# Hybrid SSM and latent-attention layer step with a seven-product squared-ReLU MLP

A Trainium2 kernel in Tile, and a series of changes to it. Each change is traced through the code, then its result is given.

The kernel runs one layer step over 1088 tokens: input projections, a state-space branch and an attention branch, their normed output projection, and an MLP. The projection matmuls run on high and low float32r halves with three products each, into PSUM tiles that `act` and `dve` evacuate. The MLP forms each block product from seven products in the order `SEQ = "XYXYXZX"`; `w_stream` yields the weight operands, `up_sums` spills block sums to the DRAM tiles `rd`, and `t_stream` loads them back for the down projection into `q4`. Generators in `live`, stepped by `pump`, interleave norms and the final scaling with the matmuls. Tile orders conflicting accesses from the order in which the code makes them, and tags such as `rq`, `wo`, `wr`, `pg` and `a` share a fixed number of slots.

## The inputs

The reference program's inputs, by name, type and shape:

~~~text
x_prompt: float32 [1, 1024, 1024]
x_sample: float32 [1, 64, 1024]
cache_kv_latent: float32 [1, 1, 512, 256]
cache_k_rope: float32 [1, 1, 512, 32]
state_ssm_re: float32 [1, 1, 32, 64]
state_ssm_im: float32 [1, 1, 32, 64]
g_mix: float32 [1, 1024]
w_in: float32 [1, 1024, 1568]
g_q_a: float32 [1, 768]
w_q_up: float32 [1, 768, 768]
g_kv_a: float32 [1, 256]
w_kv_up: float32 [1, 256, 1024]
a_re: float32 [1, 32, 64]
a_im: float32 [1, 32, 64]
log_step: float32 [1, 32]
b_re: float32 [1, 32, 64, 16]
b_im: float32 [1, 32, 64, 16]
c_re: float32 [1, 32, 16, 64]
c_im: float32 [1, 32, 16, 64]
d_skip: float32 [1, 512]
w_glu: float32 [1, 512, 512]
g_attn_out: float32 [1, 512]
g_ssm_out: float32 [1, 512]
w_out: float32 [1, 1024, 1024]
g_mlp: float32 [1, 1024]
w_up: float32 [1, 1024, 4096]
w_down: float32 [1, 4096, 1024]
g_final: float32 [1024]
~~~

## The kernel

This version passes the check below. Parts that the changes do not touch are left out, as marked.

~~~python
import math
from contextlib import ExitStack
import numpy as np
import concourse.bass as bass
import concourse.tile as tile
from concourse import mybir
from concourse._compat import with_exitstack
F32 = mybir.dt.float32
F32R = mybir.dt.float32r
I32 = mybir.dt.int32
AF = mybir.ActivationFunctionType
ALU = mybir.AluOpType
PSUM = bass.MemoryType.PSUM
NT = 1088
NP = 1024
NPAGE = 15
NW = 2
CH = [(0, 384), (384, 384), (768, 320)]
EPS = 1e-6
SCALE = 96.0 ** -0.5
MAGIC = 12582912.0
TWO_PI = 2.0 * math.pi
@with_exitstack
def tile_hybrid_step(ctx: ExitStack, tc: tile.TileContext, I: dict, O: dict):
    nc = tc.nc
    act, dve, pool, pe = nc.scalar, nc.vector, nc.gpsimd, nc.tensor
    const = ctx.enter_context(tc.tile_pool(name="const", bufs=1))
    pages = ctx.enter_context(tc.tile_pool(name="pages", bufs=NPAGE))
    pp_ = ExitStack()
    psum = pp_.enter_context(tc.tile_pool(name="psum", bufs=4, space=PSUM))
    def pg(shape, name, dt=F32):
        return pages.tile(shape, dt, tag="pg", name=name)
    ps1 = psum
    def psb(name):
        return ps1.tile([128, 512], F32, tag="b", name=name)
    def psa(name):
        return ps1.tile([128, 2, 512], F32, tag="a", name=name, bufs=2)
    def lo_sub(eng, out, src, hi):
        eng.tensor_tensor(out, src, hi, op=ALU.subtract)
    def f(ap):
        return ap.bitcast(F32)
    ident = const.tile([128, 128], F32, name="ident")
    gains = const.tile([128, 40], F32, name="gains")
# ... lines 44 to 46 left out
    ones = const.tile([128, 1], F32, name="ones")
    pool.memset(ones, 1.0)
    hpi = const.tile([128, 1], F32, name="hpi")
    act.activation(hpi, ones, AF.Copy, scale=math.pi / 2)
    kr = const.tile([128, 9, 32], F32, name="kr")
    rs = const.tile([128, 9, 8], F32, name="rs")
    negm = const.tile([128, 9, 8], F32, name="negm")
    qsc = const.tile([128, 9], F32, name="qsc")
    qsn = const.tile([128, 9], F32, name="qsn")
    def tok_tiles(c0, n):
        return [(i, min(128, NT - 128 * i)) for i in range(c0 // 128, (c0 + n + 127) // 128)]
    def col_sums(ps, sq, c0, n, base=0):
        for i, m in tok_tiles(c0, n):
            pe.matmul(ps[:m, i:i + 1], lhsT=sq[:, 128 * i - base:128 * i - base + m], rhs=ones, start=True, stop=True)
    def rsqrt_col(out, ps, dim, tmp, pre=None, eps=EPS):
        v, t = tmp
        if pre is None:
            dve.tensor_scalar(v, ps, 1.0 / dim, eps, op0=ALU.mult, op1=ALU.add)
        else:
            dve.scalar_tensor_tensor(v, ps, 1.0 / dim, pre, op0=ALU.mult, op1=ALU.mult)
            dve.tensor_scalar(v, v, EPS, None, op0=ALU.add)
        act.activation(out, v, AF.Sqrt)
        dve.reciprocal(out, out)
        dve.tensor_tensor(t, out, out, op=ALU.mult)
        dve.scalar_tensor_tensor(t, t, -0.5, v, op0=ALU.mult, op1=ALU.mult)
        dve.scalar_tensor_tensor(out, t, 1.5, out, op0=ALU.add, op1=ALU.mult)
    def rows_from(dst, col, c0, n, name):
        ps = psb(name)
        for i, m in tok_tiles(c0, n):
            pe.transpose(ps[:, 128 * i - c0:128 * i - c0 + m], col[:m, i:i + 1].to_broadcast([m, 128]), ident[:m, :m])
        act.copy(dst, ps[:, :n])
    def split_w(raw, w, src, he, le):
        hi, lo = w[:, 0], w[:, 1]
        nc.sync.dma_start(raw, src)
        if he == "a":
            act.copy(hi, raw)
        else:
            dve.tensor_copy(hi, raw)
        lo_sub(dve if le == "d" else pool, lo, raw, f(hi))
    pa = ExitStack()
    ph1 = pa.enter_context(tc.tile_pool(name="ph1", bufs=1))
    pt_ = ExitStack()
    ph1t = pt_.enter_context(tc.tile_pool(name="ph1t", bufs=1))
    ps_ = ExitStack()
    phs = ps_.enter_context(tc.tile_pool(name="phs", bufs=1, side="right"))
    def st(shape, name, dt=F32):
        return ph1.tile(shape, dt, tag="st", name=name, bufs=4)
    def raw1(shape, name):
        return ph1.tile(shape, F32, tag="raw", name=name, bufs=2)
    def load_split(src, ncol, name, he="a", le="d"):
        w = ph1.tile([128, 2, ncol], F32R, tag="w", name=name, bufs=NW)
        split_w(raw1([128, ncol], name + "r"), w, src, he, le)
        return w[:, 0], w[:, 1]
    kcs = ph1t.tile([128, 9, 2, 16], F32, name="kcs")
    rcol = ph1.tile([128, 10], F32, name="rcol")
    rc2 = ph1.tile([128, 10], F32, name="rc2")
    ctmp = [ph1.tile([128, 10], F32, name=f"ctmp{j}") for j in range(2)]
# ... lines 104 to 116 left out
    def wu_load(half, k):
        wr = st([128, 4, 272], f"wur{half}{k}")
        nc.sync.dma_start(wr, I["w_u"][4 * k:4 * k + 4, :, 272 * half:272 * half + 272].rearrange("k p c -> p k c"))
        return lambda: wu_split(half, k, wr)
    def wu_split(half, k, wr):
        w = pg([128, 2, 4, 272], f"wu{half}{k}", F32R)
        act.copy(w[:, 0], wr)
        lo_sub(dve, w[:, 1], wr, f(w[:, 0]))
        wu_pg[half].append(w)
    def u_evac(half, i, ps):
# ... lines 127 to 142 left out
        tk = ph1t.tile([128, 4, 16], F32, name=f"tk{i}", tag="tk", bufs=2)
# ... lines 144 to 149 left out
    sq_q = const.tile([128, NT], F32, name="sq_q", tag="sqc")
    cq = [None] * 3
    def cq_evac(mt, ci, ps):
        c0, n = CH[ci]
        act.activation(cq[mt // 2][:, mt % 2, c0:c0 + n], ps[:, :n], AF.Copy, scale=g_q[:, mt:mt + 1])
        if mt == 0:
            act.activation(sq_q[:, c0:c0 + n], ps[:, :n], AF.Square)
        else:
            s_ = ph1t.tile([128, 384], F32, name=f"sqq{mt}_{ci}", tag="sqt", bufs=2)
            act.activation(s_[:, :n], ps[:, :n], AF.Square)
            pool.tensor_tensor(sq_q[:, c0:c0 + n], sq_q[:, c0:c0 + n], s_[:, :n], op=ALU.add)
    def mm_x1(ps, w, c0, n, kt):
        lh, ll = w[0][:, 128 * kt:128 * kt + 128], w[1][:, 128 * kt:128 * kt + 128]
        rh, rl = xh[kt // 2][:, kt % 2, c0:c0 + n], xl[kt // 2][:, kt % 2, c0:c0 + n]
        pe.matmul(ps[:, :n], lhsT=lh, rhs=rh, start=(kt == 0), stop=False)
        pe.matmul(ps[:, :n], lhsT=lh, rhs=rl, start=False, stop=False)
        pe.matmul(ps[:, :n], lhsT=ll, rhs=rh, start=False, stop=(kt == 7))
    U = [None, None]
    a0, a1 = psa("pq0"), psa("pq1")
    acc = [a0[:, 0], a0[:, 1], psb("pq0b")]
    NF = 4
# ... lines 171 to 174 left out
    def square(kt):
        xr = xws[kt // 2][:, kt % 2]
        if kt == 0:
            act.activation(sqacc, xr, AF.Square)
        else:
            sq = st([128, NT], f"sq{kt}")
            act.activation(sq, xr, AF.Square)
            (dve if kt % 2 else pool).tensor_tensor(sqacc, sqacc, sq, op=ALU.add)
    xws = []
    for kt in range(8):
# ... lines 185 to 192 left out
        if kt == 0:
            w = ph1.tile([128, 2, 1024], F32R, tag="w", name="wa0", bufs=NW)
# ... lines 195 to 215 left out
    xs_ = ph1.tile([128, 2, 8, 128], F32R, tag="w", name="xs_", bufs=NW)
# ... lines 217 to 237 left out
    WP = 3
# ... lines 239 to 245 left out
    EO = '2301'
# ... lines 247 to 256 left out
    sp = phs.tile([128, 608], F32, name="sp")
# ... lines 258 to 264 left out
    iot = phs.tile([128, 272], F32, name="iot")
    nc.sync.dma_start(iot, I["iot"])
    fins = ph1t.tile([128, 2, 16, 2, 2], F32, name="fins")
    Wraw = [phs.tile([128, 2, 4, 32], F32, name=f"Wraw{j}") for j in range(2)]
    Hraw = [phs.tile([128, 2, 5, 32], F32, name=f"Hraw{j}") for j in range(2)]
    Tm = [phs.tile([128, 2, 128], F32R, name=f"Tm{j}") for j in range(2)]
    cnt = [0]
    def small(tag=None):
        cnt[0] += 1
        return phs.tile([128, 16], F32, name=f"sm{cnt[0]}", tag=tag or f"sm{cnt[0]}")
    def tt(out, a, b, op):
        dve.tensor_tensor(out, a, b, op=op)
    def ts2(out, a, s1, s2, o1, o2):
        dve.tensor_scalar(out, a, s1, s2, op0=o1, op1=o2)
    def stt(out, a, s, b, o1, o2):
        dve.scalar_tensor_tensor(out, a, s, b, op0=o1, op1=o2)
    def exp_small(y):
# ... lines 282 to 292 left out
        ei = phs.tile([128, 16], I32, name=f"ei{cnt[0]}", tag="ei")
        dve.tensor_copy(ei, f2)
        stt(e2, q, 1.0, ei.bitcast(F32), ALU.add, ALU.mult)
        return e2
    def round_(out, a, scale=None):
        if scale is None:
            ts2(out, a, MAGIC, MAGIC, ALU.add, ALU.subtract)
        else:
            ts2(out, a, scale, MAGIC, ALU.mult, ALU.add)
            dve.tensor_scalar(out, out, MAGIC, None, op0=ALU.subtract)
# ... lines 303 to 320 left out
    pw = ph1t.tile([128, 4, 16, 5], F32, name="pw")
    pwr = phs.tile([128, 3, 16, 4], F32, name="pwr")
# ... lines 323 to 328 left out
    def cmul(orr, oi, a, b, c, d):
        tt(t1, a, c, ALU.mult)
        tt(t2, b, d, ALU.mult)
        tt(t3, t1, t2, ALU.subtract)
        tt(t1, a, d, ALU.mult)
        tt(t2, b, c, ALU.mult)
        tt(oi, t1, t2, ALU.add)
        dve.tensor_copy(orr, t3)
    P = lambda k: (pw[:, 0, :, k], pw[:, 1, :, k])
# ... lines 338 to 368 left out
    Bb = phs.tile([128, 2, 16, 16], F32, name="Bb")
# ... lines 370 to 383 left out
    AB = 'x'
    def ssm_pair(p):
        Wr, Hr, T = Wraw[p % 2], Hraw[p % 2], Tm[p % 2]
        Up = U[p // 8][:, p % 8]
        pr = phs.tile([128, 4, 5, 16], F32, name=f"pr{p}", tag="pr")
# ... lines 389 to 423 left out
        tab = phs.tile([128, 2, 272], F32, name=f"tab{p}", tag="tab")
        wk = st([128, 2, 2, 272], f"wk{p}")
        A, B = wk[:, 0], wk[:, 1]
# ... lines 427 to 438 left out
        V = psa(f"V{p}")
# ... lines 440 to 469 left out
        Y = psb(f"Y{p}")
# ... lines 471 to 481 left out
    def ssm_done(n):
        return ssm_next[0] >= n and not any(p < n for p, _ in ssm_live)
# ... lines 484 to 498 left out
    rx2 = ph1.tile([128, 10], F32, name="rx2")
    rc3 = ph1.tile([128, 10], F32, name="rc3")
    def stats_q():
        psq = psb("psq")
        col_sums(psq, sq_q, 0, NT)
        dve.tensor_tensor(rx2, rcol, rcol, op=ALU.mult)
        for q, c in ((slice(0, 128), slice(0, 8)), (slice(0, 64), slice(8, 9))):
            rsqrt_col(rc2[q, c], psq[q, c], 768, [t[q, c] for t in ctmp], rx2[q, c])
            dve.tensor_tensor(rc2[q, c], rc2[q, c], rcol[q, c], op=ALU.mult)
        for out, s_ in ((qsc, SCALE), (qsn, -SCALE)):
            dve.tensor_scalar(out, rc2[:, 0:9], s_, None, op0=ALU.mult)
# ... lines 510 to 522 left out
    SPM = 7
    def split_cq(kt):
        if kt % 2 == 0:
            cqh[kt // 2] = pg([128, 2, NT], f"cqh{kt}", F32R)
            cql[kt // 2] = pg([128, 2, NT], f"cql{kt}", F32R)
        src = cq[kt // 2][:, kt % 2]
        act.copy(cqh[kt // 2][:, kt % 2], src)
        lo_sub(pool if str(kt) in '5' else dve, cql[kt // 2][:, kt % 2], src, f(cqh[kt // 2][:, kt % 2]))
# ... lines 531 to 567 left out
    def mm_q(ps, w, c0, n, kt):
        lh, ll = w[0][:, 128 * kt:128 * kt + 128], w[1][:, 128 * kt:128 * kt + 128]
        rh, rl = cqh[kt // 2][:, kt % 2, c0:c0 + n], cql[kt // 2][:, kt % 2, c0:c0 + n]
        pe.matmul(ps[:, :n], lhsT=lh, rhs=rh, start=(kt == 0), stop=False)
        pe.matmul(ps[:, :n], lhsT=lh, rhs=rl, start=False, stop=False)
        pe.matmul(ps[:, :n], lhsT=ll, rhs=rh, start=False, stop=(kt == 5))
    def stats_kv():
        pskv = psb("pskv")
        for ci, (c0, n) in enumerate(CH):
            s2 = ph1t.tile([128, 384], F32, name=f"s2{ci}", tag="sqt", bufs=2)
            s3 = ph1t.tile([128, 384], F32, name=f"s3{ci}", tag="sqt", bufs=2)
# ... lines 579 to 585 left out
    def latent(ci):
        c0, n = CH[ci]
        skv = ph1t.tile([128, 384], F32, name=f"skv{ci}", tag="sqt", bufs=2)
# ... lines 589 to 596 left out
    LM = 2
    EV = 2
    def evac(out, ps):
        n_ev[0] += 1
        if n_ev[0] % EV:
            act.copy(out, ps)
        else:
            dve.tensor_copy(out, ps)
    yT = [None, None]
    YO = [8, 0, 1, 2, 3, 4, 5, 6, 7]
    def y_out(j):
        yT[j] = pg([128, 2, NT], f"yT{j}")
        for i in YO:
            yk = ph1t.tile([128, 8, 32], F32, name=f"yk{j}_{i}", tag="sqt", bufs=2)
            if i < 8:
                dve.transpose(yk, U[j][:, :, 32 * i:32 * i + 32])
            else:
                us = ph1t.tile([128, 8, 32], F32, name=f"uso{j}", tag="sqt", bufs=2)
# ... lines 615 to 632 left out
    YE = 2
# ... lines 634 to 667 left out
    QK = st([128, 1088], "QK", F32R)
# ... lines 669 to 687 left out
    def rotated_sample(ta):
# ... lines 689 to 691 left out
        X = raw1([64, 256], "qrx")
# ... lines 693 to 708 left out
    vn = ph1.tile([64, 4, 2, 128], F32R, name="vn")
    clr = raw1([128, 2, 512], "clr")
    nc.sync.dma_start(clr, I["cl"])
    def mm_kv(o, ops, k):
        (lh, ll), (rh, rl) = ops
        pe.matmul(o, lhsT=lh, rhs=rh, start=(k == 0), stop=False)
        pe.matmul(o, lhsT=lh, rhs=rl, start=False, stop=False)
        pe.matmul(o, lhsT=ll, rhs=rh, start=False, stop=(k == 1))
    def w_kv(kt, mt):
        col = 256 * mt + 128 * kt
        return wkh[:, col:col + 128], wkl[:, col:col + 128]
    def w_vv(kt):
        return wvh[:, 512 * kt:512 * kt + 512], wvl[:, 512 * kt:512 * kt + 512]
# ... lines 722 to 734 left out
    fo = ph1t.tile([128, 2, 16, 2], F32, name="fo", tag="sqt", bufs=2)
    ft = ph1t.tile([128, 4, 16, 2], F32, name="ft", tag="sqt", bufs=2)
# ... lines 737 to 750 left out
    phq = pq_.enter_context(tc.tile_pool(name="phq", bufs=1, side="right"))
    kT_h = phq.tile([128, 2, NP], F32R, name="kT_h")
    kT_l = phq.tile([128, 2, NP], F32R, name="kT_l")
    mrow = phq.tile([1, 256], F32R, name="mrow")
# ... lines 755 to 792 left out
    def split_v(v, ps):
        z = ps.rearrange("p (k c) -> p k c", k=4)
        act.copy(v[:, :, 0], z)
        lo_sub(dve, v[:, :, 1], z, f(v[:, :, 0]))
    kp = [pg([128, 2, NT], f"kp{j}") for j in range(2)]
    SQ = st([128, 4, 128], "SQ", F32R)
    kn = [SQ[:, :, 64 * r:64 * r + 64] for r in range(2)]
    qsd = const.tile([128, 2, 4, 128], F32R, name="qsd", tag="sqc")
# ... lines 801 to 806 left out
    def new_values():
        for j in range(2):
            vp[j] = pg([128, 8, 256], f"vp{j}")
        for i in range(8):
            values_new(i)
            yield
    aS = const.tile([128, 4, 64], F32, name="aS")
    def head_rows(h):
        if h % 2 == 0:
            return slice(0, 64), 64, slice(0, 96)
        return slice(64, 128), 32, slice(0, 128)
    def load_v(src, nj, name, h, rows=128, dst=None, j0=0):
        if VHP and rows == 128 and nj == 8:
            (pool if VHP == 1 else dve).tensor_copy(dst[:rows, j0:j0 + nj, 0:64], src)
        else:
            act.copy(dst[:rows, j0:j0 + nj, 0:64], src)
        lo_sub(pool, dst[:rows, j0:j0 + nj, 64:128], src, f(dst[:rows, j0:j0 + nj, 0:64]))
    staged = {}
    NMP = 0; STP = 1; VHP = 2
# ... lines 826 to 855 left out
    KR = QK[:, 0:576].rearrange("p (a c) -> p a c", a=2)
    QR = QK[:, 576:1088].rearrange("p (h c) -> p h c", h=8)
    act.copy(KR[0:64], ckr)
    lo_sub(dve, KR[64:96], ckr[0:32], f(KR[0:32]))
    def sample_pair(mt):
        S = psa(f"Ss{mt}")
# ... lines 862 to 880 left out
        PT = [st([128, 5, 128], f"PTs{x}{mt}", F32R) for x in "hl"]
# ... lines 882 to 900 left out
        o = ph1.tile([128, 128], F32, name=f"os{mt}", tag="os", bufs=2)
# ... lines 902 to 910 left out
    HW = 0; HN = 2; H0 = 8
    H1 = 1; NV = 1; RK = 2; FT = 2
    def hpump():
        nonlocal h, wait
        if h < 4 and len(heads) < HN and wait <= 0:
            heads.append([sample_pair(h), 0])
            h, wait = h + 1, HW
# ... lines 918 to 927 left out
    def others_y():
        return [g for g in others if g[0] == 1]
    def direct(h):
        rn = head_rows(h)[0]
        for z, (hi, lo) in ((qn[0], (qT_h[h], qT_l[h])), (kp[0], (kT_h[:, h], kT_l[:, h]))):
            act.copy(hi[rn], z[rn, 0, 0:NP])
            lo_sub(dve if h == 0 else pool, lo[rn], z[rn, 0, 0:NP], f(hi[rn]))
    def rope_queries(h):
        _, r0, _ = head_rows(h)
        for dst, s in ((qT_h, qrh), (qT_l, qrl)):
            for k in range(2):
                nc.sync.dma_start(f(dst[h % 2][r0 + 16 * k:r0 + 16 * k + 16]), f(s[16 * h:16 * h + 16, k, 0:NP]))
    qT_h, qT_l = [None, None], [None, None]
    def early_queries():
        pt_.close()
        phr = pr_.enter_context(tc.tile_pool(name="phr", bufs=1, side="right"))
        qT_h[0] = phr.tile([128, NP], F32R, name="qT_h0")
        qT_l[0] = phr.tile([128, NP], F32R, name="qT_l0")
        early_q.append(1)
        rope_queries(0)
        direct(0)
# ... lines 949 to 957 left out
    vc = [pg([128, 2, 4, 2, 128], "vc0", F32R), ph1.tile([128, 2, 4, 2, 128], F32R, name="vc1", tag="w", bufs=NW)]
# ... lines 959 to 994 left out
    ph2 = pb.enter_context(tc.tile_pool(name="ph2", bufs=1))
    aT = [pg([128, 2, NT], "aT0"), None]
    early = {}
    ORD = [0, 1, 6, 7, 2, 3, 4, 5]
    SB = []
    items = [(h, i) for h in range(8) for i in ORD]
    NBS = [max(ORD[2 * j + 1], ORD[2 * j + 5]) + 1 for j in range(2)]
    def p2(shape, dt, name, tag, bufs):
        if tag in early:
            return early.pop(tag)
        return ph2.tile(shape, dt, name=name, tag=tag, bufs=bufs)
# ... lines 1006 to 1008 left out
    for z, x in ((qT_h, "h"), (qT_l, "l")):
        z[1] = ph2.tile([128, NP], F32R, name=f"qT_{x}1")
# ... lines 1011 to 1025 left out
    def scores(h, i):
        _, _, rk = head_rows(h)
        b = h % 2
        W = 128 * (i + 1)
        S = psb(f"S{h}_{i}")[:, None, :] if i in SB else psa(f"S{h}_{i}")
# ... lines 1031 to 1071 left out
    rinv = const.tile([128, 8, 8], F32, name="rinv")
    sq_a = const.tile([128, NT], F32, name="sq_a", tag="sqc")
    def squares(kt, c0, n):
        a = aT[kt // 2][:, kt % 2, c0:c0 + n]
        if kt == 0:
            act.activation(sq_a[:, c0:c0 + n], a, AF.Square)
        else:
            t = p2([128, 512], F32, f"sa{kt}_{c0}", "ri", 2)
            act.activation(t[:, :n], a, AF.Square)
            pool.tensor_tensor(sq_a[:, c0:c0 + n], sq_a[:, c0:c0 + n], t[:, :n], op=ALU.add)
# ... lines 1082 to 1096 left out
    def sample_out(j):
        act.copy(aT[j][:, :, 1024:1088], aS[:, 2 * j:2 * j + 2])
        for k in range(2):
            squares(2 * j + k, 1024, 64)
# ... lines 1101 to 1103 left out
    LAG = 3
# ... lines 1105 to 1140 left out
    GS, GM = 48, 1
    for n, (h, i) in enumerate(items):
# ... lines 1143 to 1152 left out
        if n > GS and n % GM == 0:
            next(gl, None)
        Pt, ex = scores(h, i)
        pend.append((h, i, Pt))
        if len(pend) > LAG:
            back(n)
            flush()
# ... lines 1160 to 1165 left out
    pb.close()
    pr_.close()
    pq_.close()
    pc = ExitStack()
    ph3 = pc.enter_context(tc.tile_pool(name="ph3", bufs=1))
    def rq(shape, name, dt=F32):
        return ph3.tile(shape, dt, name=name, tag="rq", bufs=6)
    def t384(name):
        return rq([128, 512], name)
    def wr8(shape, name, dt=F32):
        return ph3.tile(shape, dt, name=name, tag="wr", bufs=2)
    def wo4(shape, name, dt=F32):
        return ph3.tile(shape, dt, name=name, tag="wo", bufs=6)
    def load3(src, name, kind, he="a", le="p"):
        w = pg([128, 2, 1024], name, F32R) if kind == "p" else wr8([128, 2, 1024], name, F32R)
        split_w(wo4([128, 1024], name + "r"), w, src, he, le)
        return w
    cth = [ph3.tile([128, 9], F32, name=f"cth{j}") for j in range(3)]
    sq_s = rq([128, NT], "sq_s")
    def col_rsqrt(ps, dim, eps=EPS):
        for m, c in ((128, slice(0, 8)), (64, slice(8, 9))):
            rsqrt_col(cth[0][:m, c], ps[:m, c], dim, [t[:m, c] for t in cth[1:]], eps=eps)
    def glu(mt):
        w = glu_in[mt // 2][2]
        for ci, (c0, n) in enumerate(CH):
            ps = psb(f"pg{mt}_{ci}")
            for kt in range(4):
                col = 512 * (mt % 2) + 128 * kt
                lh, ll = w[:, 0, col:col + 128], w[:, 1, col:col + 128]
                rh, rl = (glu_in[kt // 2][x][:, kt % 2, c0:c0 + n] for x in range(2))
                pe.matmul(ps[:, :n], lhsT=lh, rhs=rh, start=(kt == 0), stop=False)
                pe.matmul(ps[:, :n], lhsT=lh, rhs=rl, start=False, stop=False)
                pe.matmul(ps[:, :n], lhsT=ll, rhs=rh, start=False, stop=(kt == 3))
            sg = t384(f"sg{mt}_{ci}")
            act.activation(sg[:, :n], ps[:, :n], AF.Tanh, scale=0.5)
            y_ = yT[mt // 2][:, mt % 2, c0:c0 + n]
            stt(y_, sg[:, :n], 1.0, y_, ALU.add, ALU.mult)
            if mt == 0:
                act.activation(sq_s[:, c0:c0 + n], y_, AF.Square)
            else:
                s_ = t384(f"ss{mt}_{ci}")
                act.activation(s_[:, :n], y_, AF.Square)
                pool.tensor_tensor(sq_s[:, c0:c0 + n], sq_s[:, c0:c0 + n], s_[:, :n], op=ALU.add)
    NHE = dict(pra='2', prs='x')
    NLE = dict(pra='012', prs='13')
    def normed(src, gain, rows, hi, lo, name):
        for ci, (c0, n) in enumerate(CH):
            rows_from(rows[:, c0:c0 + n], cth[0], c0, n, f"{name}{ci}")
            yield
        for ci, (c0, n) in enumerate(CH):
            for kt in range(4):
                z = src[kt // 2][:, kt % 2, c0:c0 + n]
                stt(z, z, gain[:, kt:kt + 1], rows[:, c0:c0 + n], ALU.mult, ALU.mult)
                hh_ = hi[kt // 2][:, kt % 2, c0:c0 + n]
                if str(kt) in NHE[name]:
                    dve.tensor_copy(hh_, z)
                else:
                    act.copy(hh_, z)
                lo_sub(pool if str(kt) in NLE[name] else dve, lo[kt // 2][:, kt % 2, c0:c0 + n], z, f(hh_))
            yield
    WHE, WLE = '02', '2357'
    def wo_load(kt):
        w = load3(I["w_out"][kt], f"wo{kt}", "ppwwpppp"[kt], "d" if str(kt) in WHE else "a", "p" if str(kt) in WLE else "d")
        return w[:, 0], w[:, 1]
    wo = [wo_load(kt) for kt in range(4)]
    glu(0)
    psn = psb("psn_a")
# ... lines 1233 to 1238 left out
    for _ in range(3):
        next(na)
    NH, NC = NT // 2, NT // 4
    hp = [[pg([128, 8, NC], f"hp{c}{t}") for t in range(2)] for c in range(2)]
    for c in range(2):
        for t in range(2):
            c0 = NH * t + NC * c
            nc.sync.dma_start(hp[c][t], I["x"][:, :, c0:c0 + NC].rearrange("k p c -> p k c"))
    glu(2)
    next(na)
    glu(3)
    for _ in na:
        pass
    sh = [pg([128, 2, NT], f"sh{j}", F32R) for j in range(2)]
    sl = [pg([128, 2, NT], f"sl{j}", F32R) for j in range(2)]
    pp_.close()
    psum = ctx.enter_context(tc.tile_pool(name="psum2", bufs=4, space=PSUM))
    dram = ctx.enter_context(tc.tile_pool(name="spill", bufs=1, space=bass.MemoryType.DRAM))
    def psa(name):
        return psum.tile([128, 2, 512], F32, tag="a", name=name)
    def psb(name):
        return psa(name)[:, 0]
    def rows_from(dst, col, c0, n, name):
        ps = psb(name)
        for i, m in tok_tiles(c0, n):
            pe.transpose(ps[:, 128 * i - c0:128 * i - c0 + m], col[:m, i:i + 1].to_broadcast([m, 128]), ident[:m, :m])
        act.copy(dst, ps[:, :n])
    live = []
    def pump(n=1):
        for _ in range(n):
            for g in list(live):
                try:
                    next(g)
                except StopIteration:
                    live.remove(g)
    def wo_part(w, zh, zl_, c, t, mp):
# ... lines 1275 to 1285 left out
        dve.tensor_tensor(o, ps[:, :, :NC], o, op=ALU.add)
        pump()
    def ssm_norm():
        psn = psb("psn_s")
        col_sums(psn, sq_s, 0, NT)
        col_rsqrt(psn, 512, 4 * EPS)
        yield
        yield
        yield from normed(yT, g_ss, sq_s, sh, sl, "prs")
        wo2.extend(wo_load(4 + kt) for kt in range(4))
    wo2 = []
    parts = [(c, t) for c in range(2) for t in range(2)]
    order = [(c, t, mp) for mp in range(4) for c, t in parts]
    for c, t, mp in order[:2]:
        wo_part(wo, ah, al, c, t, mp)
    live.append(ssm_norm())
    for c, t, mp in order[2:]:
        wo_part(wo, ah, al, c, t, mp)
    while live:
        pump()
    SEQ = "XYXYXZX"
    GO = [1, 2, 3, 4, 5, 6, 7, 0]
    SETS = [(0, 1), *((n,) for n in range(2, 16)), (0, 1), *((16 + 2 * g + jp,) for g in GO for jp in range(2))]
    def w_stream():
        raws = {}
        def load(j):
            if j < len(SETS) and j not in raws:
                raws[j] = [wr8([128, 4, 512], f"wr{j}_{n}") for n in SETS[j]]
                for n, raw in zip(SETS[j], raws[j]):
                    nc.sync.dma_start(raw, I["w_up"][n] if n < 16 else I["w_dn"][n - 16])
        for j, ns in enumerate(SETS):
            load(j)
            ss = [ph3.tile([128, 512], F32, name=f"ws{j}_{n}", tag="ws", bufs=2) for n in ns]
            for i in range(7):
                for n, raw, s_ in zip(ns, raws[j], ss):
                    a11, a12, a21, a22 = (raw[:, q] for q in range(4))
                    src = s_
                    if i == 0:
                        src = a11
                    elif i == 1:
                        dve.tensor_tensor(s_, a21, a22, op=ALU.add)
                    elif i == 2:
                        dve.tensor_tensor(s_, s_, a11, op=ALU.subtract)
                    elif i == 3:
                        dve.tensor_tensor(s_, a12, s_, op=ALU.subtract)
                    elif i == 4:
                        dve.tensor_tensor(a21, a11, a21, op=ALU.subtract)
                        src = a21
                    else:
                        src = (a12, a22)[i - 5]
                    if i == 6 and j == len(SETS) - 1:
                        w = const.tile([128, 2, 512], F32R, name=f"wl{j}_{i}", tag="sqc")
                    else:
                        w = wo4([128, 2, 512], f"wl{j}_{n}_{i}", F32R)
                    act.copy(w[:, 0], src)
                    late = j > 0 and len(ns) > 1 and i in (2, 4) and n == 0
                    lo_sub(dve if late else pool, w[:, 1], src, f(w[:, 0]))
                    if i == 2 and len(ns) == 1 and j + 1 < len(SETS) and len(SETS[j + 1]) == 1:
                        load(j + 1)
                    yield w
            del raws[j]
    wst = w_stream()
    ahead = []
    def w_next():
        w = ahead.pop(0)
        ahead.extend([x for x in [next(wst, None)] if x is not None])
        return w
    hs = dram.tile([128, 8, NT], F32, name="hs")
    rd = [dram.tile([2, 128, 7, NH], F32, name=f"rd{g}") for g in range(8)]
    TT = 68
    col = [ph3.tile([128, 8], F32, name=f"col{j}") for j in range(4)]
    Hop = [[], []]
    def sums(sq, name):
        ps = psb(name + "s")
        for t in range(2):
            for j in range(4):
                pe.matmul(ps[:TT, 4 * t + j:4 * t + j + 1], lhsT=sq[:, t, TT * j:TT * j + TT], rhs=ones,
                          start=True, stop=True)
        return ps
    def inv_rows(ps, name):
        rsqrt_col(col[0][:TT], ps[:TT, 0:8], 1024, [t[:TT] for t in col[1:3]])
        yield
        pr_ = psa(name + "r")
        for t in range(2):
            for j in range(4):
                pe.transpose(pr_[:, t, TT * j:TT * j + TT], col[0][:TT, 4 * t + j:4 * t + j + 1].to_broadcast([TT, 128]),
                             ident[:TT, :TT])
        rows = rq([128, 2, NC], name + "rows")
        act.copy(rows, pr_[:, :, :NC])
        return rows
# ... lines 1376 to 1389 left out
    def mlp_norm(c):
# ... lines 1391 to 1393 left out
        def quarter(k, t):
            for kt in range(4 * k, 4 * k + 4):
                z = hp[c][t][:, kt]
                stt(z, z, g_ml[:, kt:kt + 1], rows[:, t], ALU.mult, ALU.mult)
            return hp[c][t][:, 4 * k:4 * k + 4]
        def operand(src, le):
            h = pg([128, 2, 4, NC], f"ho{c}_{len(Hop[c])}", F32R)
            act.copy(h[:, 0], src)
            lo_sub(le, h[:, 1], src, f(h[:, 0]))
            Hop[c].append(h)
# ... lines 1404 to 1426 left out
        operand(t2, dve)
    def three(o, l, r, first, last):
        (lh, ll), (rh, rl) = l, r
        pe.matmul(o, lhsT=lh, rhs=rh, start=first, stop=False, skip_group_check=True)
        pe.matmul(o, lhsT=lh, rhs=rl, start=False, stop=False, skip_group_check=True)
        pe.matmul(o, lhsT=ll, rhs=rh, start=False, stop=last, skip_group_check=True)
    def up_product(w, o, i, c, first):
        for kt in range(4):
            l = [w[:, x, 128 * kt:128 * kt + 128] for x in range(2)]
            r = [Hop[c][i][:, x, kt] for x in range(2)]
            three(o, l, r, first and kt == 0, kt == 3)
    def relu2(z):
        stt(z, z, 0.0, z, ALU.max, ALU.mult)
    def up_evac(i, o, z):
        if i in (0, 1, 2):
            act.copy(z(*((0, 0), (1, 1), (1, 0))[i]), o)
        elif i in (3, 4, 5):
            z = z(*((1, 0), (1, 1), (0, 0))[i - 3])
            dve.tensor_tensor(z, o, z, op=ALU.add)
            relu2(z)
        else:
            z = z(0, 1)
            act.activation(z, o, AF.Relu)
            stt(z, o, 0.0, z, ALU.max, ALU.mult)
    def up_sums(b, parts):
        g, k = b // 2, b % 2
        rc, re = rq([128, 2, NH], f"rc{b}"), rq([128, 2, NH], f"re{b}")
        out = rd[g][k]
        for cs, rt in parts:
            (b11, b21), (b12, b22) = ([t[:, q] for q in range(2)] for t in rt)
            c_, e_ = rc[:, :, cs], re[:, :, cs]
            dve.tensor_tensor(c_[:, 0], b12, b11, op=ALU.subtract)
            dve.tensor_tensor(c_[:, 1], b22, c_[:, 0], op=ALU.subtract)
            dve.tensor_tensor(e_[:, 0], b22, b12, op=ALU.subtract)
            dve.tensor_tensor(e_[:, 1], b21, c_[:, 1], op=ALU.subtract)
            nc.sync.dma_start(out[:, 0:6:5, cs], rt[0])
            nc.sync.dma_start(out[:, 3:4, cs], rt[1][:, 1:2])
        nc.sync.dma_start(out[:, 1:3], rc)
        nc.sync.dma_start(out[:, 4:7:2], re)
    for _ in range(4):
        ahead.append(next(wst))
    part = {}
    for c in range(2):
        nsq.append(rq([128, 2, NC], f"nsq{c}"))
        for t in range(2):
            for mp in range(4):
                wo_part(wo2, sh, sl, c, t, mp)
                norm_sq(c, t, mp, part)
        live.append(mlp_norm(c))
    Top, rrs = {}, {}
    def rr_load(n):
        for m in range(rr_n[0], min(n + 1, 56)):
            g, i = divmod(m, 7)
            rrs[m] = rq([128, 2, NH], f"rr{g}_{i}")
            nc.sync.dma_start(rrs[m], rd[GO[g]][:, :, i].rearrange("k p c -> p k c"))
            rr_n[0] = m + 1
    rr_n = [0]
    def t_stream():
        for g in range(8):
            Top[g] = []
            for i in range(7):
                rr_load(7 * g + i + 1)
                z = rrs.pop(7 * g + i)
                h = pg([128, 2, 2, NH], f"to{g}_{i}", F32R)
                act.copy(h[:, 0], z)
                lo_sub(dve, h[:, 1], z, f(h[:, 0]))
                Top[g].append(h)
                yield
    tst = t_stream()
    hold = pg([128, 2, 2, 2, NC], "hold")
    def up_pair(c):
        rt = [[hold[:, s_, k] if c == 0 else rq([128, 2, NC], f"rb{s_}{k}") for k in range(2)] for s_ in range(2)]
        made = {}
        for i, x in enumerate(SEQ):
            first = x not in made
            if first:
                made[x] = psa(f"{x}p{c}")
            for s_ in range(2):
                w = w_next()
                while len(Hop[c]) <= i:
                    pump()
                o = made[x][:, s_, :NC]
                up_product(w, o, i, c, first)
                up_evac(i, o, lambda k, q: rt[s_][k][:, q])
            pump()
            if c == 1 and 1 <= i < 5:
                next(tst)
        return rt
    def up_set(b):
        rt = [rq([128, 2, NH], f"r{x}{b}") for x in "ab"]
        made = {}
        for i, x in enumerate(SEQ):
            w = w_next()
            first = x not in made
            if first:
                made[x] = psa(f"{x}{b}")
            for c in range(2):
                while len(Hop[c]) <= i:
                    pump()
                up_product(w, made[x][:, c, :NC], i, c, first)
            up_evac(i, made[x][:, :, :NC], lambda k, q: rt[k][:, q].rearrange("p (c n) -> p c n", c=2))
            pump()
        up_sums(b, [(slice(0, NH), rt)])
    up_pair(0)
    for b in range(2, 16):
        up_set(b)
    rt = up_pair(1)
    for s_ in range(2):
        up_sums(s_, [(slice(0, NC), [hold[:, s_, k] for k in range(2)]), (slice(NC, NH), rt[s_])])
    q4 = [[pg([128, 4, NH], f"q{k}{t}") for t in range(2)] for k in range(2)]
    begun = set()
    def residual(k, t, h):
        z = rq([128, 2, NH], f"rs{k}{t}{h}")
        j = 4 * k + 2 * h
        nc.sync.dma_start(z, hs[:, j:j + 2, NH * t:NH * t + NH])
        o = q4[k][t][:, 2 * h:2 * h + 2]
        dve.tensor_tensor(o, o, z, op=ALU.add)
    def dn_product(w, o, g, i, jl, c, first):
        for k in range(2):
            l = [w[:, x, 256 * k + 128 * jl:256 * k + 128 * jl + 128] for x in range(2)]
            r = [Top[g][i][:, x, k, NC * c:NC * c + NC] for x in range(2)]
            three(o[:, c, :NC], l, r, first and k == 0, k == 1)
    TAKE = [[(0, 0)], [(1, 1)], [(0, 1)], [(0, 1)], [(1, 1)], [(0, 0)], [(1, 0)]]
    def dn_evac(i, o, m, cs):
        for k, t in TAKE[i]:
            z = q4[k][t][:, m].rearrange("p (c n) -> p c n", c=2)[:, cs[0]:cs[-1] + 1]
            if (k, t, m) in begun:
                dve.tensor_tensor(z, o[:, cs[0]:cs[-1] + 1, :NC], z, op=ALU.add)
            else:
                begun.add((k, t, m))
                act.copy(z, o[:, :, :NC])
    sqp = []
    def final_first():
        for c in range(2):
            cc = slice(NC * c, NC * c + NC)
            sqp.append(rq([128, 2, NC], f"fsq{c}"))
            for t in range(2):
                s_ = rq([128, 2, 2, NC], f"fp{c}{t}")
                for k in range(2):
                    act.activation(s_[:, k], q4[k][t][:, 0:2, cc], AF.Square)
                pool.tensor_tensor(s_[:, 0], s_[:, 0], s_[:, 1], op=ALU.add)
                pool.tensor_tensor(sqp[c][:, t], s_[:, 0, 0], s_[:, 0, 1], op=ALU.add)
                yield
        for k in range(2):
            for j in range(2):
                for t in range(2):
                    z = q4[k][t][:, j]
                    act.activation(z, z, AF.Copy, scale=g_fi[:, 4 * k + j:4 * k + j + 1])
                yield
    def final_half(c, t):
        cc = slice(NC * c, NC * c + NC)
        end = c == 1 and t == 0
        ps = psb(f"f{c}{t}s")
        sq = rq([128, 2, 2, NC], f"fs{c}{t}")
        ks = (0, 1)
        def col_sum(z, n):
            for j in range(4):
                pe.matmul(ps[:TT, 4 * n + j:4 * n + j + 1], lhsT=z[:, TT * j:TT * j + TT], rhs=ones, start=True, stop=True)
        def gain(k, j):
            z = q4[k][t][:, j, cc]
            act.activation(z, z, AF.Copy, scale=g_fi[:, 4 * k + j:4 * k + j + 1])
        col_sum(sqp[c][:, t], 0)
        for k in ks:
            for j in range(2):
                act.activation(sq[:, k, j], q4[k][t][:, 2 + j, cc], AF.Square)
            if not (end and k == 1):
                for j in range(2):
                    gain(k, 2 + j)
            for j in range(2):
                col_sum(sq[:, k, j], 1 + 2 * k + j)
            yield
        cl_ = [x[:TT, 4 * t:4 * t + 4] for x in col[:3]]
        tot = col[3][:TT, 4 * t:4 * t + 4]
        dve.tensor_reduce(tot, ps[:TT, 0:20].rearrange("p (n j) -> p j n", j=4), axis=mybir.AxisListType.X, op=ALU.add)
        rsqrt_col(cl_[0], tot, 1024, cl_[1:])
        pr_ = psb(f"f{c}{t}r")
        for j in range(4):
            pe.transpose(pr_[:, TT * j:TT * j + TT], cl_[0][:, j:j + 1].to_broadcast([TT, 128]), ident[:TT, :TT])
        c0 = NH * t + NC * c
        for k in range(2):
            for h in range(2):
                z = q4[k][t][:, 2 * h:2 * h + 2, cc]
                if end and k == 1 and h == 1:
                    for j in range(2):
                        stt(z[:, j], z[:, j], g_fi[:, 6 + j:7 + j], pr_[:, :NC], ALU.mult, ALU.mult)
                else:
                    dve.tensor_tensor(z, z, pr_[:, None, :NC].to_broadcast([128, 2, NC]), op=ALU.mult)
                (nc.scalar if end and h else nc.sync).dma_start(O["y"][:, 4 * k + 2 * h:4 * k + 2 * h + 2, c0:c0 + NC], z)
            yield
    for g in range(8):
        for jp in range(2):
            last = g == 7 and jp == 1
            made = {}
            for cs in ([[0], [1]] if last else [[0, 1]]):
                if last and cs == [0]:
                    live.append(final_first())
                    ws = [w_next() for _ in range(7)]
                for i, x in enumerate(SEQ):
                    w = ws[i] if last else w_next()
                    while g == 0 and jp == 0 and len(Top[0]) < min(7, i + 2):
                        next(tst)
                    for jl in range(2):
                        if (x, jl) not in made:
                            made[x, jl] = psa(f"d{x}{g}{jp}{jl}")
                        o = made[x, jl]
                        for c in cs:
                            first = (x, jl, c) not in made
                            made[x, jl, c] = 1
                            dn_product(w, o, g, i, jl, c, first)
                        dn_evac(i, o, 2 * jp + jl, cs)
                    if (jp == 0 and i >= 3) or (jp == 1 and i < 3):
                        next(tst, None)
                    if 2 <= g < 6 and i == 3:
                        residual((g - 2) // 2, (g - 2) % 2, jp)
                    pump()
                    if last and cs == [1] and i == 4:
                        live.append(final_half(1, 1))
                    elif last and cs == [1] and i == 5:
                        live.append(final_half(1, 0))
                        pump()
                if last and cs == [0]:
                    while live:
                        pump()
                    live.append(final_half(0, 1))
                    live.append(final_half(0, 0))
    while live:
        pump()
    pc.close()
def _perm():
    cols = []
    for i in range(8):
        for t in range(4):
            cols += [128 * i + 4 * c + t for c in range(32)]
    for t in range(4):
        cols += [1024 + 4 * c + t for c in range(16)]
    return np.array(cols)
def _constants(perm):
# ... lines 1664 to 1668 left out
    kcs = np.zeros((128, 9, 2, 16), f4)
    for k, t in enumerate((cos, sin)):
        kcs[:, :8, k] = t[:NP].reshape(8, 128, 16).transpose(1, 0, 2)
        kcs[:, 8, k].reshape(4, 32, 16)[:, :16] = t[NP:].reshape(4, 16, 16)
    qcs = np.stack([np.tile(cos.T, (8, 1)), np.tile(sin.T, (8, 1))], 1)
# ... lines 1674 to 1678 left out
def _layout(i):
# ... lines 1680 to 1712 left out
    dsk = np.tile(a["d_skip"][0].reshape(16, 32).T, (4, 1))
# ... lines 1714 to 1719 left out
_OUTS = {"y": (128, 8, NT), "lat": (128, 2, NT), "kr": (128, 9, 32), "fin": (128, 2, 16, 2)}
def _build(nc, shapes):
    I = {k: nc.dram_tensor(f"in_{k}_dram", s, F32, kind="ExternalInput").ap() for k, s in shapes.items()}
    O = {k: nc.dram_tensor(f"out_{k}_dram", s, F32, kind="ExternalOutput").ap() for k, s in _OUTS.items()}
    with tile.TileContext(nc, schedule_with_timeline_sim=True) as tc:
        tile_hybrid_step(tc, I, O)
# ... lines 1726 to 1736 left out
def kernel(**inputs):
    import concourse.bacc as _bacc
    from concourse.bass_utils import run_bass_kernel_spmd as _run
    arrays = _layout(inputs)
    nc = _bacc.Bacc("TRN2", target_bir_lowering=False, num_devices=1)
    _build(nc, {k: v.shape for k, v in arrays.items()})
    r = _run(nc, [{f"in_{k}_dram": v for k, v in arrays.items()}], core_ids=[0])
    return _results({k: r.results[0][f"out_{k}_dram"] for k in _OUTS})
~~~

## The check

Each version is built for the chip and then run in the instruction-level simulator with its race detector on. The run must end, and the outputs must be finite and agree with the reference within bounds. A version can fail by a data race (a PSUM bank conflict among them), a semaphore race, a deadlock, NaN or inf, wrong values, a read of memory that it has not written, or a refusal by the build. The simulator fills memory that was never written with NaN and refuses most reads of bytes that still belong to an earlier tile. Tile gives a tile its slot at its first write; tiles of one tag take their slots in the order in which the code first writes them, while other ready work may be reordered; a deadlock over slots is found when the kernel is built.

## Change 1, to the kernel above

~~~diff
--- before.py
+++ after.py
@@ -1581,7 +1581,8 @@
         ks = (0, 1)
         def col_sum(z, n):
             for j in range(4):
-                pe.matmul(ps[:TT, 4 * n + j:4 * n + j + 1], lhsT=z[:, TT * j:TT * j + TT], rhs=ones, start=True, stop=True)
+                pe.matmul(ps[:TT, j:j + 1], lhsT=z[:, TT * j:TT * j + TT], rhs=ones, start=(n == 0), stop=(n == 4),
+                          skip_group_check=True)
         def gain(k, j):
             z = q4[k][t][:, j, cc]
             act.activation(z, z, AF.Copy, scale=g_fi[:, 4 * k + j:4 * k + j + 1])
~~~

In `final_half`, `col_sum` now accumulates its five groups of matmuls into `ps` columns 0 to 3, with `start` only at `n == 0` and `stop` only at `n == 4`, instead of writing twenty separate columns. Two things are to be checked: whether each column's partial sum survives the `start` matmuls of its neighbours in that bank, and whether `tensor_reduce` over `ps[:TT, 0:20]` reads only written columns.

For `n == 0`, four matmuls carry `start=True` into columns 0 to 3 of one bank. The Trainium skill ("PSUM — Partial Sum Buffer") states that such a matmul clears the written bits of the whole bank in the quadrants it writes, not the data. After `j == 3` only column 3 keeps its bit. The `n == 1` matmuls then overwrite columns 0 to 2, and three `sqp` sums are lost. That fault shows only in finished outputs.

All five groups now write `ps[:TT, 0:4]`, while `tensor_reduce` still reads `ps[:TT, 0:20]`. Columns 4 to 19 are never written through this tile. `final_half(0, 1)` stands first in `live`, so `f01s` meets this first.

The `dZ` tiles take the slots that the `dY` tiles release, so when `f01s` needs a slot the four `psum2` slots hold `dX710`, `dX711`, `dZ710` and `dZ711`. The last `dn_evac` of `dZ710` is at `i == 5`, that of the X tiles at `i == 6`, so `f01s` takes the bytes of `dZ710`, which wrote 272 columns there. The reduction reads 16 columns still belonging to `dZ710` and the run stops; a chip would add those old products.

Verdict: it reads memory that it has not written, or goes out of bounds.

Result: the version read memory that it had not written, or went out of bounds.

~~~text
RuntimeError: Attempt to read data for psum tensor f01s_14979 (id: 585) accessed memory that's potentially conflicting with
  - dZ710_14929 (line 1258, id: 583)
~~~

## Change 2, to the kernel above

~~~diff
--- before.py
+++ after.py
@@ -1172,13 +1172,20 @@
         return ph3.tile(shape, dt, name=name, tag="rq", bufs=6)
     def t384(name):
         return rq([128, 512], name)
-    def wr8(shape, name, dt=F32):
-        return ph3.tile(shape, dt, name=name, tag="wr", bufs=2)
+    def wr4(shape, name, dt=F32):
+        return ph3.tile(shape, dt, name=name, tag="wr", bufs=4)
     def wo4(shape, name, dt=F32):
         return ph3.tile(shape, dt, name=name, tag="wo", bufs=6)
     def load3(src, name, kind, he="a", le="p"):
-        w = pg([128, 2, 1024], name, F32R) if kind == "p" else wr8([128, 2, 1024], name, F32R)
-        split_w(wo4([128, 1024], name + "r"), w, src, he, le)
+        if kind == "p":
+            w = pg([128, 2, 1024], name, F32R)
+            split_w(wo4([128, 1024], name + "r"), w, src, he, le)
+            return [w[:, x] for x in range(2)]
+        w = [wr4([128, 1024], f"{name}{x}", F32R) for x in "hl"]
+        raw = wo4([128, 1024], name + "r")
+        nc.sync.dma_start(raw, src)
+        (act.copy if he == "a" else dve.tensor_copy)(w[0], raw)
+        lo_sub(dve if le == "d" else pool, w[1], raw, f(w[0]))
         return w
     cth = [ph3.tile([128, 9], F32, name=f"cth{j}") for j in range(3)]
     sq_s = rq([128, NT], "sq_s")
@@ -1225,8 +1232,8 @@
             yield
     WHE, WLE = '02', '2357'
     def wo_load(kt):
-        w = load3(I["w_out"][kt], f"wo{kt}", "ppwwpppp"[kt], "d" if str(kt) in WHE else "a", "p" if str(kt) in WLE else "d")
-        return w[:, 0], w[:, 1]
+        return load3(I["w_out"][kt], f"wo{kt}", "ppwwpppp"[kt], "d" if str(kt) in WHE else "a",
+                     "p" if str(kt) in WLE else "d")
     wo = [wo_load(kt) for kt in range(4)]
     glu(0)
     psn = psb("psn_a")
@@ -1310,15 +1317,16 @@
         raws = {}
         def load(j):
             if j < len(SETS) and j not in raws:
-                raws[j] = [wr8([128, 4, 512], f"wr{j}_{n}") for n in SETS[j]]
-                for n, raw in zip(SETS[j], raws[j]):
-                    nc.sync.dma_start(raw, I["w_up"][n] if n < 16 else I["w_dn"][n - 16])
+                raws[j] = [[wr4([128, 2, 512], f"wr{j}_{n}{y}") for y in range(2)] for n in SETS[j]]
+                for y in range(2):
+                    for n, raw in zip(SETS[j], raws[j]):
+                        nc.sync.dma_start(raw[y], (I["w_up"][n] if n < 16 else I["w_dn"][n - 16])[:, y:y + 3:2])
         for j, ns in enumerate(SETS):
             load(j)
             ss = [ph3.tile([128, 512], F32, name=f"ws{j}_{n}", tag="ws", bufs=2) for n in ns]
             for i in range(7):
                 for n, raw, s_ in zip(ns, raws[j], ss):
-                    a11, a12, a21, a22 = (raw[:, q] for q in range(4))
+                    a11, a12, a21, a22 = (raw[q % 2][:, q // 2] for q in range(4))
                     src = s_
                     if i == 0:
                         src = a11
@@ -1452,15 +1460,15 @@
         g, k = b // 2, b % 2
         rc, re = rq([128, 2, NH], f"rc{b}"), rq([128, 2, NH], f"re{b}")
         out = rd[g][k]
-        for cs, rt in parts:
-            (b11, b21), (b12, b22) = ([t[:, q] for q in range(2)] for t in rt)
+        for cs, (b11, b21, b12, b22) in parts:
             c_, e_ = rc[:, :, cs], re[:, :, cs]
             dve.tensor_tensor(c_[:, 0], b12, b11, op=ALU.subtract)
             dve.tensor_tensor(c_[:, 1], b22, c_[:, 0], op=ALU.subtract)
             dve.tensor_tensor(e_[:, 0], b22, b12, op=ALU.subtract)
             dve.tensor_tensor(e_[:, 1], b21, c_[:, 1], op=ALU.subtract)
-            nc.sync.dma_start(out[:, 0:6:5, cs], rt[0])
-            nc.sync.dma_start(out[:, 3:4, cs], rt[1][:, 1:2])
+            for n, z in ((0, b11), (5, b21), (3, b22)):
+                nc.sync.dma_start(out[:, n, cs], z)
+            yield
         nc.sync.dma_start(out[:, 1:3], rc)
         nc.sync.dma_start(out[:, 4:7:2], re)
     for _ in range(4):
@@ -1495,7 +1503,7 @@
     tst = t_stream()
     hold = pg([128, 2, 2, 2, NC], "hold")
     def up_pair(c):
-        rt = [[hold[:, s_, k] if c == 0 else rq([128, 2, NC], f"rb{s_}{k}") for k in range(2)] for s_ in range(2)]
+        rt = [hold[:, s_] if c == 0 else rq([128, 2, 2, NC], f"rb{s_}") for s_ in range(2)]
         made = {}
         for i, x in enumerate(SEQ):
             first = x not in made
@@ -1507,7 +1515,7 @@
                     pump()
                 o = made[x][:, s_, :NC]
                 up_product(w, o, i, c, first)
-                up_evac(i, o, lambda k, q: rt[s_][k][:, q])
+                up_evac(i, o, lambda k, q: rt[s_][:, k, q])
             pump()
             if c == 1 and 1 <= i < 5:
                 next(tst)
@@ -1526,13 +1534,18 @@
                 up_product(w, made[x][:, c, :NC], i, c, first)
             up_evac(i, made[x][:, :, :NC], lambda k, q: rt[k][:, q].rearrange("p (c n) -> p c n", c=2))
             pump()
-        up_sums(b, [(slice(0, NH), rt)])
+        for _ in up_sums(b, [(slice(0, NH), [t[:, q] for t in rt for q in range(2)])]):
+            pass
     up_pair(0)
     for b in range(2, 16):
         up_set(b)
     rt = up_pair(1)
-    for s_ in range(2):
-        up_sums(s_, [(slice(0, NC), [hold[:, s_, k] for k in range(2)]), (slice(NC, NH), rt[s_])])
+    def pair_sums():
+        for s_ in range(2):
+            yield from up_sums(s_, [(c_, [t[:, k, q] for k in range(2) for q in range(2)])
+                                    for c_, t in ((slice(0, NC), hold[:, s_]), (slice(NC, NH), rt[s_]))])
+            yield
+    live.append(pair_sums())
     q4 = [[pg([128, 4, NH], f"q{k}{t}") for t in range(2)] for k in range(2)]
     begun = set()
     def residual(k, t, h):
~~~

The `wr` buffers become four half-size slots, the weight loads are split to match, and `up_sums` becomes a generator whose last use, `pair_sums`, is pumped during the down projection. Two things are to be checked: whether every `wr` half gets a slot released by tiles whose last use does not wait on it, and whether `pair_sums` writes all of `rd[0]` before `rr_load` reads it.

The `wr` tag has four slots of 4 KiB. The halves of `w_out` blocks 2 and 3 fill them, and their readers, the `wo_part(wo, ah, al, c, t, mp)` calls, stand before `w_stream`. Set 0 takes all four. Set 1 loads two after set 0's last reads, and each single set followed by another single set loads that next set at `i == 2`, into two halves that earlier sets have finished with. Set 15 loads four after set 14 is read. For slots, these reads wait only on `ws` and `wo`, freed by earlier splits and by matmuls on earlier operands (the very last operand takes `sqc`). Planes `y:y + 3:2` match `raw[q % 2][:, q // 2]`.

`pair_sums` needs six `next` calls: for each `s_`, two parts and one call that issues the `rc` and `re` DMAs. The seven pumps of `g == 0`, `jp == 0` cover them by `i == 5`. `GO` places `rd[0]` last, so `rr_load` first names it for `m` = 49, at the 49th step of `t_stream`. Twelve steps are done after `g == 0` and seven more per `g`, so that step falls in `g == 6`. `up_set` drains its own generator with `for _ in`. In `rq`, `rb0` and `rb1` stay until `pair_sums` reads them, and the other four slots circulate: the `rr` tiles end with their splits, `rc` and `re` with their DMAs.

Verdict: it passes the check.

Result: the version passed the check.

## Change 3, on top of change 2

~~~diff
--- before.py
+++ after.py
@@ -1348,7 +1348,7 @@
                     act.copy(w[:, 0], src)
                     late = j > 0 and len(ns) > 1 and i in (2, 4) and n == 0
                     lo_sub(dve if late else pool, w[:, 1], src, f(w[:, 0]))
-                    if i == 2 and len(ns) == 1 and j + 1 < len(SETS) and len(SETS[j + 1]) == 1:
+                    if i == (2 if len(ns) == 1 else 4) and n == ns[-1] and len(SETS[min(j + 1, len(SETS) - 1)]) == 1:
                         load(j + 1)
                     yield w
             del raws[j]
@@ -1580,12 +1580,6 @@
                 pool.tensor_tensor(s_[:, 0], s_[:, 0], s_[:, 1], op=ALU.add)
                 pool.tensor_tensor(sqp[c][:, t], s_[:, 0, 0], s_[:, 0, 1], op=ALU.add)
                 yield
-        for k in range(2):
-            for j in range(2):
-                for t in range(2):
-                    z = q4[k][t][:, j]
-                    act.activation(z, z, AF.Copy, scale=g_fi[:, 4 * k + j:4 * k + j + 1])
-                yield
     def final_half(c, t):
         cc = slice(NC * c, NC * c + NC)
         end = c == 1 and t == 0
@@ -1595,23 +1589,27 @@
         def col_sum(z, n):
             for j in range(4):
                 pe.matmul(ps[:TT, 4 * n + j:4 * n + j + 1], lhsT=z[:, TT * j:TT * j + TT], rhs=ones, start=True, stop=True)
-        def gain(k, j):
-            z = q4[k][t][:, j, cc]
-            act.activation(z, z, AF.Copy, scale=g_fi[:, 4 * k + j:4 * k + j + 1])
-        col_sum(sqp[c][:, t], 0)
+        if end:
+            col_sum(sqp[c][:, t], 0)
         for k in ks:
             for j in range(2):
                 act.activation(sq[:, k, j], q4[k][t][:, 2 + j, cc], AF.Square)
-            if not (end and k == 1):
-                for j in range(2):
-                    gain(k, 2 + j)
-            for j in range(2):
-                col_sum(sq[:, k, j], 1 + 2 * k + j)
+                if end:
+                    col_sum(sq[:, k, j], 1 + 2 * k + j)
             yield
         cl_ = [x[:TT, 4 * t:4 * t + 4] for x in col[:3]]
-        tot = col[3][:TT, 4 * t:4 * t + 4]
-        dve.tensor_reduce(tot, ps[:TT, 0:20].rearrange("p (n j) -> p j n", j=4), axis=mybir.AxisListType.X, op=ALU.add)
+        tot = ps[:TT, 0:4]
+        if end:
+            tot = col[3][:TT, 0:4]
+            dve.tensor_reduce(tot, ps[:TT, 0:20].rearrange("p (n j) -> p j n", j=4), axis=mybir.AxisListType.X, op=ALU.add)
+        else:
+            pool.tensor_tensor(sq[:, 0], sq[:, 0], sq[:, 1], op=ALU.add)
+            pool.tensor_tensor(sq[:, 0, 0], sq[:, 0, 0], sq[:, 0, 1], op=ALU.add)
+            pool.tensor_tensor(sq[:, 0, 0], sq[:, 0, 0], sqp[c][:, t], op=ALU.add)
+            yield
+            col_sum(sq[:, 0, 0], 0)
         rsqrt_col(cl_[0], tot, 1024, cl_[1:])
+        yield
         pr_ = psb(f"f{c}{t}r")
         for j in range(4):
             pe.transpose(pr_[:, TT * j:TT * j + TT], cl_[0][:, j:j + 1].to_broadcast([TT, 128]), ident[:TT, :TT])
@@ -1619,11 +1617,9 @@
         for k in range(2):
             for h in range(2):
                 z = q4[k][t][:, 2 * h:2 * h + 2, cc]
-                if end and k == 1 and h == 1:
-                    for j in range(2):
-                        stt(z[:, j], z[:, j], g_fi[:, 6 + j:7 + j], pr_[:, :NC], ALU.mult, ALU.mult)
-                else:
-                    dve.tensor_tensor(z, z, pr_[:, None, :NC].to_broadcast([128, 2, NC]), op=ALU.mult)
+                for j in range(2):
+                    n = 4 * k + 2 * h + j
+                    stt(z[:, j], z[:, j], g_fi[:, n:n + 1], pr_[:, :NC], ALU.mult, ALU.mult)
                 (nc.scalar if end and h else nc.sync).dma_start(O["y"][:, 4 * k + 2 * h:4 * k + 2 * h + 2, c0:c0 + NC], z)
             yield
     for g in range(8):
~~~

`w_stream` now also loads the next set ahead at `i == 4` of a two-block set, and `final_half` applies every gain in its last multiply and, except at the end, adds the squares on `pool` before one `col_sum`. Two things are to be checked: whether the early `load(j + 1)` takes only `wr` halves already fully read, and whether every `q4` column is scaled by `g_fi` exactly once.

A two-block set holds four `wr` halves: `raw[0]` with `a11` and `a21`, `raw[1]` with `a12` and `a22`, per block. At `i == 4` the subtraction, `act.copy` and `lo_sub` on `a21` are the last reads of `raw[0]`, and `n == ns[-1]` places the load after the second block's. Two halves are then free, and a one-block set needs two. Steps 5 and 6 read only `raw[1]`, whose halves go to the next load at `i == 2` of the following set. In the last set, `load(32)` does nothing, since `j < len(SETS)` is false.

`final_first` no longer scales by `g_fi`, and `final_half` no longer contains `gain`. The `stt` loop runs `n = 4 * k + 2 * h + j` over 0 to 7 on `cc`, in four calls over `c` and `t`, so each element is scaled once. The squares stand ahead of it: `final_first` is drained before the first `final_half`, and columns 2 and 3 are squared above the `stt`. Three `pool` adds fold `sq` and `sqp` into one plane, whose `col_sum` writes exactly `tot`; at the end, 20 columns are written and 20 reduced.

Verdict: it passes the check.

Result: the version passed the check.

## Change 4, on top of change 3

~~~diff
--- before.py
+++ after.py
@@ -1577,9 +1577,15 @@
                 s_ = rq([128, 2, 2, NC], f"fp{c}{t}")
                 for k in range(2):
                     act.activation(s_[:, k], q4[k][t][:, 0:2, cc], AF.Square)
-                pool.tensor_tensor(s_[:, 0], s_[:, 0], s_[:, 1], op=ALU.add)
-                pool.tensor_tensor(sqp[c][:, t], s_[:, 0, 0], s_[:, 0, 1], op=ALU.add)
+                e = dve if t else pool
+                e.tensor_tensor(s_[:, 0], s_[:, 0], s_[:, 1], op=ALU.add)
+                e.tensor_tensor(sqp[c][:, t], s_[:, 0, 0], s_[:, 0, 1], op=ALU.add)
                 yield
+        for k in range(2):
+            for j in range(2):
+                z = q4[k][1][:, j]
+                act.activation(z, z, AF.Copy, scale=g_fi[:, 4 * k + j:4 * k + j + 1])
+            yield
     def final_half(c, t):
         cc = slice(NC * c, NC * c + NC)
         end = c == 1 and t == 0
@@ -1603,23 +1609,35 @@
             tot = col[3][:TT, 0:4]
             dve.tensor_reduce(tot, ps[:TT, 0:20].rearrange("p (n j) -> p j n", j=4), axis=mybir.AxisListType.X, op=ALU.add)
         else:
-            pool.tensor_tensor(sq[:, 0], sq[:, 0], sq[:, 1], op=ALU.add)
-            pool.tensor_tensor(sq[:, 0, 0], sq[:, 0, 0], sq[:, 0, 1], op=ALU.add)
-            pool.tensor_tensor(sq[:, 0, 0], sq[:, 0, 0], sqp[c][:, t], op=ALU.add)
+            e = dve if t else pool
+            e.tensor_tensor(sq[:, 0], sq[:, 0], sq[:, 1], op=ALU.add)
+            e.tensor_tensor(sq[:, 0, 0], sq[:, 0, 0], sq[:, 0, 1], op=ALU.add)
+            e.tensor_tensor(sq[:, 0, 0], sq[:, 0, 0], sqp[c][:, t], op=ALU.add)
             yield
             col_sum(sq[:, 0, 0], 0)
         rsqrt_col(cl_[0], tot, 1024, cl_[1:])
+        if t:
+            for k in range(2):
+                for j in range(2):
+                    z = q4[k][t][:, 2 + j, cc]
+                    act.activation(z, z, AF.Copy, scale=g_fi[:, 4 * k + 2 + j:4 * k + 3 + j])
         yield
         pr_ = psb(f"f{c}{t}r")
         for j in range(4):
             pe.transpose(pr_[:, TT * j:TT * j + TT], cl_[0][:, j:j + 1].to_broadcast([TT, 128]), ident[:TT, :TT])
         c0 = NH * t + NC * c
+        if t:
+            rows = rq([128, NC], f"f{c}{t}w")
+            act.copy(rows, pr_[:, :NC])
         for k in range(2):
             for h in range(2):
                 z = q4[k][t][:, 2 * h:2 * h + 2, cc]
-                for j in range(2):
-                    n = 4 * k + 2 * h + j
-                    stt(z[:, j], z[:, j], g_fi[:, n:n + 1], pr_[:, :NC], ALU.mult, ALU.mult)
+                if t:
+                    pool.tensor_tensor(z, z, rows[:, None, :].to_broadcast([128, 2, NC]), op=ALU.mult)
+                else:
+                    for j in range(2):
+                        n = 4 * k + 2 * h + j
+                        stt(z[:, j], z[:, j], g_fi[:, n:n + 1], pr_[:, :NC], ALU.mult, ALU.mult)
                 (nc.scalar if end and h else nc.sync).dma_start(O["y"][:, 4 * k + 2 * h:4 * k + 2 * h + 2, c0:c0 + NC], z)
             yield
     for g in range(8):
@@ -1643,16 +1661,22 @@
                             made[x, jl, c] = 1
                             dn_product(w, o, g, i, jl, c, first)
                         dn_evac(i, o, 2 * jp + jl, cs)
+                        if last and cs == [1]:
+                            pump()
                     if (jp == 0 and i >= 3) or (jp == 1 and i < 3):
                         next(tst, None)
                     if 2 <= g < 6 and i == 3:
                         residual((g - 2) // 2, (g - 2) % 2, jp)
-                    pump()
-                    if last and cs == [1] and i == 4:
-                        live.append(final_half(1, 1))
-                    elif last and cs == [1] and i == 5:
-                        live.append(final_half(1, 0))
+                    if not (last and cs == [1]):
                         pump()
+                    if last and cs == [1]:
+                        if i == 4:
+                            live.append(final_half(1, 1))
+                        elif i == 5:
+                            end = final_half(1, 0)
+                            next(end)
+                        elif i == 6:
+                            live.insert(0, end)
                 if last and cs == [0]:
                     while live:
                         pump()
~~~

The `t == 1` tail moves to `act` gains, `dve` sums and a `pool` multiply by `rows`, while the last pass pumps after every `jl` and steps `final_half(1, 0)` by hand before inserting it into `live`. Two things are to be checked: whether `final_half(1, 0)` reads each `q4[k][0]` only after its last `dn_evac`, and whether the new order of first writes leaves `psum2` and `rq` slots obtainable.

`TAKE` names `(0, 0)` at `i` 0 and 5, and `(1, 0)` at 6. `next(end)` stands after the `jl` loop of `i == 5`, so the squares of `q4[0][0]` follow both evacuations, and the body stops at its first `yield`. `live.insert(0, end)` stands after both evacuations of `i == 6`, and no pump reaches `end` before that, so `q4[1][0]` is squared when complete.

In `psum2`, `dZ710` and `dZ711` wait for the two `dY` slots. The `c == 1` products on `dY` first-write nothing and do not depend on `dZ`, so they go ahead. Then come `f01s`, `f00s`, `f01r`, `f00r`, `f10s`, `f11s`, `f11r`, `f10r`. The first four follow `dZ` and `dX`, whose last products wait on no `f` tile. `f10s` stays until `end` reduces it; the others end with `rsqrt_col`, the copy to `rows` or the `stt`, so three slots circulate.

In `rq`, `fsq0`, `fsq1`, `fs01`, `fs00`, `f01w` and `fs11` fill six slots. `fs10` and `f11w` take slots that the `c == 0` sums and multiplies have already read out.

Verdict: it passes the check.

Result: the version passed the check.

## Change 5, to the kernel above

~~~diff
--- before.py
+++ after.py
@@ -1333,7 +1333,7 @@
                         src = a21
                     else:
                         src = (a12, a22)[i - 5]
-                    if i == 6 and j == len(SETS) - 1:
+                    if i == 6 and n == 31:
                         w = const.tile([128, 2, 512], F32R, name=f"wl{j}_{i}", tag="sqc")
                     else:
                         w = wo4([128, 2, 512], f"wl{j}_{n}_{i}", F32R)
~~~

The weight operand placed in the `const` tile tagged `sqc` is now chosen by `i == 6 and n == 31` instead of by the last entry of `SETS`. Two things are to be checked: whether the seven operands that the last set keeps in `ws` can all obtain their slots, given six in tag `wo`, and whether the `sqc` slot is free when block 31 first writes it.

`GO` ends in 0, so the last entry of `SETS` is `(17,)`, while block 31 is set 29. All seven operands of the last set are therefore `wo` tiles, and the tag has six slots. The seventh waits for the first, whose last matmuls are at `cs == [1]`, `i == 0`. These stand later in the code than `cs == [0]`, `i == 6`, which needs the seventh. They write `o[:, c, :NC]` with `c` 1, the second bank of `dX710` and `dX711`, while the blocked matmuls write the first bank. Both tiles already have slots and the first operand is complete, so this ready work goes ahead and frees the slot.

`const` has `bufs=1`, and its `sqc` slot holds 4352 bytes against 4096 for the operand. Block 31 occurs once in `SETS`, so one operand uses it. `sq_q`, `qsd` and `sq_a` are made before `pb.close()`, whereas block 31 is split during `g == 6` of the down projection. Tile holds its first write until the earlier tile is released, and no use of those three tiles that is shown waits on a `w_stream` operand.

Verdict: it passes the check.

Result: the version passed the check.

## Change 6, to the kernel above

~~~diff
--- before.py
+++ after.py
@@ -1478,7 +1478,7 @@
         for m in range(rr_n[0], min(n + 1, 56)):
             g, i = divmod(m, 7)
             rrs[m] = rq([128, 2, NH], f"rr{g}_{i}")
-            nc.sync.dma_start(rrs[m], rd[GO[g]][:, :, i].rearrange("k p c -> p k c"))
+            nc.sync.dma_start(rrs[m], rd[g][:, :, i].rearrange("k p c -> p k c"))
             rr_n[0] = m + 1
     rr_n = [0]
     def t_stream():
~~~

`rr_load` now reads the down projection's inputs from `rd[g]` in plain order instead of from `rd[GO[g]]`. Two things are to be checked: whether each `rd[g]` has been written by `up_sums` before the `rr_load` that reads it is issued, and whether the block loaded into `Top[g]` is the one whose `w_dn` weights `SETS` delivers at that step.

`up_set(b)` for `b` 2 to 15 fills `rd[1]` to `rd[7]`, since `up_sums` uses `g, k = b // 2, b % 2`. `rd[0]` belongs to blocks 0 and 1. Their second column half comes from `up_pair(1)`, and `up_sums(s_, ...)` is called for them only after `rt = up_pair(1)` returns.

Inside `up_pair(1)`, `next(tst)` runs at `i` 1 to 4. The first step calls `rr_load(1)`, which loads `m` 0 and 1, and the fourth reaches `m` 4. With `rd[g]`, all five loads name `rd[0]`. They precede its writers in the code, so Tile sees no earlier write to wait for and only holds the later writes behind these reads. The DMAs take memory that was never written, and a chip would take whatever DRAM held.

The weights disagree too. `SETS` still follows `GO`, so set 16 is block 18, for group 1, while `Top[0]` holds group 0. That fault would give wrong sums, but the loads from `rd[0]` are issued before any down-projection matmul uses `Top[0]`.

Verdict: it produces NaN or inf.

Result: the version produced NaN or inf.

~~~text
NonfiniteError: rd0_7010 has 139264 nan elements, 100%
~~~
